# A change to a kernel

A Trainium2 kernel in raw Bass. Each change is traced through the code before it is run; then its result is given, and at the end why.

## The inputs

From the reference program:

~~~python
D_MODEL = 1024
BATCH = 1
SEQ = 512
DEPTH = 1
D_MIX = D_MODEL
D_POOL = D_MIX // 2
POOL_WINDOWS = (2, 4, 8, 16)
N_POOL_GROUPS = len(POOL_WINDOWS)
POOL_GROUP = D_POOL // N_POOL_GROUPS
D_SSM = D_MIX - D_POOL
SSM_GROUP = 16
N_SSM_GROUPS = D_SSM // SSM_GROUP
SSM_STATE = 64
N_DIR = 2
DT_MIN = 0.001
DT_MAX = 0.1
N_EXPERT_GROUPS = 4
EXPERTS_PER_GROUP = 8
TOP_K_IN_GROUP = 2
D_EXPERT = D_MODEL // 4
D_PLE = 256
RMS_EPS = 1e-6
kernel_name = 'hymba_pool_s5_hmoe_block'
F32 = jnp.float32
~~~

The reference program's inputs, by name, type and shape:

~~~text
x: float32 [1, 512, 1024]
p: float32 [1, 1, 512, 256]
g_mix: float32 [1, 1024]
w_in: float32 [1, 1024, 1024]
pool_w: float32 [1, 4, 128, 128]
pool_scale: float32 [1, 512]
ssm_a_re: float32 [1, 2, 32, 64]
ssm_a_im: float32 [1, 2, 32, 64]
ssm_log_dt: float32 [1, 2, 32]
ssm_b_re: float32 [1, 2, 32, 64, 16]
ssm_b_im: float32 [1, 2, 32, 64, 16]
ssm_c_re: float32 [1, 2, 32, 16, 64]
ssm_c_im: float32 [1, 2, 32, 16, 64]
ssm_d: float32 [1, 512]
glu_w: float32 [1, 512, 512]
glu_b: float32 [1, 512]
w_out: float32 [1, 1024, 1024]
g_ffn: float32 [1, 1024]
router_grp_w: float32 [1, 1024, 4]
router_grp_b: float32 [1, 4]
router_exp_w: float32 [1, 4, 1024, 8]
router_exp_b: float32 [1, 4, 8]
exp_w_gate: float32 [1, 4, 8, 1024, 256]
exp_w_up: float32 [1, 4, 8, 1024, 256]
exp_w_down: float32 [1, 4, 8, 256, 1024]
g_ple: float32 [1, 1024]
ple_gate_w: float32 [1, 1024, 1024]
ple_gate_b: float32 [1, 1024]
ple_proj_w: float32 [1, 256, 1024]
g_final: float32 [1024]
~~~

## The kernel

This version passes the check below. Parts that the changes do not touch are left out, as marked.

~~~python
from contextlib import ExitStack
import concourse.bass as bass
import numpy as np
from concourse import mybir
ALU = mybir.AluOpType
ACT = mybir.ActivationFunctionType
AX = mybir.AxisListType
F32 = mybir.dt.float32
I32 = mybir.dt.int32
P = 128
T = 512
DM = 1024
NT = T // P
KC = DM // P
DP = 512
WINDOWS = (2, 4, 8, 16)
PAD = 8
PW_ = T + 2 * PAD
G = 32
CH = 16
NS = 64
L = 8
NCH = T // L
GB = 8
NB = G // GB
NG = 4
NEG = 8
NE = NG * NEG
DE = 256
DPLE = 256
EPS = 1e-6
CAP = 64
ROUNDS = T // CAP
RING = 4
# ... lines 35 to 40 left out
EMPTY = 2 * T
def constants():
    ident = np.eye(P, dtype=np.float32)
    tri = np.triu(np.ones((P, P), np.float32), 1)
    ones = np.ones((P, P), np.float32)
    edge = np.ones((4, 2, PAD), np.float32)
    for i, w in enumerate(WINDOWS):
        for k in range(PAD):
            edge[i, 0, k] = w / (min(k - w // 2 + w, T) - max(k - w // 2, 0))
            t = T - PAD + k
            edge[i, 1, k] = w / (min(t - w // 2 + w, T) - max(t - w // 2, 0))
    edge = np.broadcast_to(edge.reshape(1, -1), (P, 64))
    number = np.broadcast_to(np.arange(NE, dtype=np.float32), (P, NE))
    lower = np.broadcast_to(np.arange(NEG, 0, -1).astype(np.float32), (P, NEG))
# ... lines 55 to 62 stand in the diff
    return bass.AP(t, p0 * width + off, [[width, p1 - p0]] + [list(d) for d in dims])
def dr(a, off, dims):
    return bass.AP(a.tensor, off, [list(d) for d in dims])
def least(eng, sem, value):
    if isinstance(value, int) and value <= 0:
        return
    eng.wait_ge(sem, value)
class Chain:
    def __init__(self, eng, sem):
        self.eng, self.sem, self.n = eng, sem, 0
    def do(self, ins):
        ins.then_inc(self.sem, 1)
        self.n += 1
        return self.n
    def settle(self):
        self.eng.wait_ge(self.sem, self.n)
def build(nc, A, out):
    ctx = ExitStack()
    with ctx:
        def sb(name, width, dt=F32):
            return ctx.enter_context(nc.sbuf_tensor(name, [P, width], dt))
        def sem(name):
            return ctx.enter_context(nc.semaphore(name))
        def scratch(name, shape, dt=F32):
            return nc.dram_tensor(name, shape, dt, kind="Internal").ap()
        ALL = (0, P)
        FWD, BWD = (0, NS), (NS, P)
        SLOT = 3 * KC * DE
        ring = sb("ring", RING * SLOT)
        h = sb("h", NT * DM)
        big = sb("big", KC * DM)
        ut = sb("ut", KC * T)
        moe = sb("moe", 6144)
        zbuf = sb("zbuf", NB * T + 4 * PW_)
        cst = sb("cst", C_END)
        rw = sb("rw", KC * (NG + NE))
        vec = sb("vec", 24 + 12)
        small = sb("small", 64 + 8 * G)
        rbias = sb("rbias", NG + NE)
        logit = sb("logit", NT * (NG + NE))
        tblw = sb("tblw", NE, I32)
# ... lines 104 to 107 left out
        flag = sb("flag", 1, I32)
        slot_i = sb("slot_i", 2 * NT, I32)
        pair_i = sb("pair_i", 2 * NT, I32)
        fill = sb("fill", P, I32)
        vrow = sb("vrow", P)
        bank = [ctx.enter_context(nc.psum_tensor(f"bank{k}", [P, 512], F32)) for k in range(8)]
        V_MIX, V_FFN, V_PLE, V_POOL, V_D, V_GLU = 0, 8, 16, 24, 28, 32
        S_SS, S_RS, S_EPS, S_W1, S_W2, S_SS2, S_RS2, S_SS3, S_RS3, S_SS4, S_RS4 = (
# ... lines 116 to 118 left out
        R_U = 9216
# ... lines 120 to 122 left out
        R_T = R_W + 2048
# ... lines 124 to 130 left out
        R_GLU = R_T
        R_Y = R_U
        R_YC = R_X
        R_ZG = R_X + 2048
# ... lines 135 to 137 left out
        M_WT, M_XO, M_XN = 0, 0, 0
        M_PT, M_PW = 4096, 4096 + 2 * PW_
        M_PPW, M_PIN, M_PPT = 0, 2048, 3072
        M_XT, M_HG, M_SG, M_HT, M_Y, M_XG = 0, 2048, 2176, 2432, 2688, 4096
        Z_SSM, Z_POOL = 0, NB * T
        Q = {}
        q = 0
        for name, n in (("gm", NT), ("d4", NT * 4), ("e4", NT * 4), ("gs", NT), ("gp", NT),
# ... lines 146 to 154 stand in the diff
        z_d = scratch("z_d", [P, G * NCH])
        y_d = scratch("y_d", [P, G * NCH])
        k_d = scratch("k_d", [G * CH, 15 * CH])
        v_d = scratch("v_d", [T, DM])
        tbl_d = scratch("tbl_d", [T * NE, 1], I32)
        pairs_d = scratch("pairs_d", [4 * T, DM // 2])
        ld_c, ld_small, ld_vec, ld_win0, ld_win1, ld_b, ld_craw, ld_poolw = (
            sem(n) for n in ("ld_c", "ld_small", "ld_vec", "ld_win0", "ld_win1", "ld_b", "ld_craw", "ld_poolw"))
# ... lines 163 to 169 stand in the diff
        xn_done, vec_done = sem("xn_done"), sem("vec_done")
        vec_ps, c_ps, c_done, lam_dt, lam_arg, lam_exp, lam_red, lam_sin, lam_done, lam_ps, lam_lane = (
            sem(n) for n in ("vec_ps", "c_ps", "c_done", "lam_dt", "lam_arg", "lam_exp", "lam_red", "lam_sin",
                             "lam_done", "lam_ps", "lam_lane"))
        pow_done, pin_done, pc_done = sem("pow_done"), sem("pin_done"), sem("pc_done")
        win_ps, zs_done, zs_stored = sem("win_ps"), sem("zs_done"), sem("zs_stored")
        u_ready = [sem(f"u_ready{m}") for m in range(NB)]
        yc_ready = [sem(f"yc_ready{m}") for m in range(NB)]
        w_built, wt_ps, wt_done, e_ps, e_done = (
            sem(n) for n in ("w_built", "wt_ps", "wt_done", "e_ps", "e_done"))
        cw_built, k_ps, k_done, k_stored, toep_ready, tu_done = (
            sem(n) for n in ("cw_built", "k_ps", "k_done", "k_stored", "toep_ready", "tu_done"))
        zp_ps, zp_done, diff_done, a_ps, a_done, wo0_ps, wo0_sb, wo0_done = (
            sem(n) for n in ("zp_ps", "zp_done", "diff_done", "a_ps", "a_done", "wo0_ps", "wo0_sb", "wo0_done"))
        scan_a, scan_b, xo_re, xo_im, y_ps, y_sb, y_stored = (
            sem(n) for n in ("scan_a", "scan_b", "xo_re", "xo_im", "y_ps", "y_sb", "y_stored"))
# ... lines 186 to 194 stand in the diff
        ys_stored = [sem(f"ys_stored{k}") for k in range(2)]
        gi_set, si_set = sem("gi_set"), sem("si_set")
        xT_ps, xT_sb, gu_ps, sg_sb, hg_sb, hT_ps, hT_sb, dn_ps, dn_sb = (
            sem(n) for n in ("xT_ps", "xT_sb", "gu_ps", "sg_sb", "hg_sb", "hT_ps", "hT_sb", "dn_ps", "dn_sb"))
        o_w, o_tbl, o_idx, o_xg, o_xT_ps, o_xT, o_gu, o_sg, o_hg, o_hT_ps, o_hT, o_dn, o_dn_sb, o_st, o_turn = (
            sem("o_" + n) for n in ("w", "tbl", "idx", "xg", "xT_ps", "xT", "gu", "sg", "hg", "hT_ps", "hT",
                                    "dn", "dn_sb", "st", "turn"))
        moe_done, eps_set = sem("moe_done"), sem("eps_set")
        ld_pairs = [sem(f"ld_pairs{t}") for t in range(NT)]
        comb, r_done, gate_ps, gate_in, gate_sb, gated, fin_done = (
            sem(n) for n in ("comb", "r_done", "gate_ps", "gate_in", "gate_sb", "gated", "fin_done"))
        stored = sem("stored")
        ident = at(cst, ALL, C_ID, [[1, P]])
        ident32 = at(cst, (0, 32), C_ID, [[1, 32]])
        K_BANKS = ((4, 5, 6), (7, 2, 3))
        E_YP, E_RN, E_SG, E_GF, E_BP, E_O = 0, 4096, 8192, 12288, 13312, 14336
# ... lines 211 to 220 left out
        def shift(i, u, d):
            return i + (u + d) // RING, (u + d) % RING
        def valid(i, u):
            return not isinstance(i, int) or 0 <= i < NE // RING
        def sweep(eng, step):
            for u in range(RING):
                step(0, u)
            with eng.Fori(1, NE // RING - 1) as i:
                for u in range(RING):
                    step(i, u)
            for u in range(RING):
# ... lines 232 to 243 stand in the diff
            sp.dma_start(cst[:, :], A["consts"]).then_inc(ld_c, 16)
            for t in range(NT):
                sp.dma_start(at(h, ALL, t * DM, [[1, DM]]), x_d[t * P:(t + 1) * P, :]).then_inc(ld_x[t], 16)
            for n, name in enumerate(("ssm_a_re", "ssm_a_im")):
                sp.dma_start(at(ring, (0, G), R_LAM + n * P, [[NS, 2], [1, NS]]),
                             dr(A[name], 0, [[NS, G], [G * NS, 2], [1, NS]])).then_inc(ld_small, 16)
            for d in range(2):
                sp.dma_start(at(ring, (0, G), R_LAM + 2 * P + d, [[1, 1]]),
                             dr(A["ssm_log_dt"], d * G, [[1, G], [1, 1]])).then_inc(ld_small, 16)
            for n, name in enumerate(("g_mix", "g_ffn", "g_ple")):
                sp.dma_start(at(vec, ALL, 8 * n, [[1, KC]]), dr(A[name], 0, [[KC, P], [1, KC]])).then_inc(ld_vec, 16)
# ... lines 255 to 313 left out
            sp.dma_start(at(ring, ALL, R_GLU, [[DP, 4], [1, DP]]),
                         dr(A["glu_w"], 0, [[DP, P], [P * DP, 4], [1, DP]])).then_inc(ld_glu, 16)
            sp.wait_ge(xo_re, 4)
            sp.wait_ge(xo_im, 4)
            for m in range(NB):
                sp.wait_ge(y_sb, m + 1)
                sp.dma_start(dr(y_d, m * T, [[G * NCH, P], [1, T]]),
                             at(ring, ALL, R_Y + m * T, [[1, T]])).then_inc(y_stored, 16)
                sp.wait_ge(y_stored, 16 * (m + 1))
                for g in range(GB):
# ... lines 324 to 338 stand in the diff
            sp.wait_ge(wo1_ps, 2 * NT)
            sp.dma_start(at(big, ALL, 0, [[1, KC * DM]]),
                         dr(A["ple_gate_w"], 0, [[KC * DM, P], [1, KC * DM]])).then_inc(ld_wple, 16)
            with sp.Fori(1, NE // RING) as i:
# ... lines 343 to 357 stand in the diff
            for t in range(NT):
                if t >= 2:
                    sp.wait_ge(comb, 2 * (t - 1))
                sp.dma_start(at(ring, ALL, E_YP + (t % 2) * 2 * DM, [[1, 2 * DM]]),
                             dr(pairs_d, t * P * 2 * DM, [[2 * DM, P], [1, 2 * DM]])).then_inc(ld_pairs[t], 16)
            sp.dma_start(at(ring, ALL, E_BP, [[1, DM]]),
                         dr(A["ple_gate_b"], 0, [[0, P], [1, DM]])).then_inc(ld_fin, 16)
            sp.dma_start(at(ring, ALL, E_GF, [[1, DM]]),
                         dr(A["g_final"], 0, [[0, P], [1, DM]])).then_inc(ld_fin, 16)
# ... lines 367 to 372 left out
        def _(act):
            def copy(o, i, signal):
                act.activation(o, i, ACT.Copy).then_inc(signal, 1)
# ... lines 376 to 487 left out
            act.wait_ge(d4_done, 1)
            act.activation(at(ut, ALL, Q["e4"], [[1, NT * 4]]), at(ut, ALL, Q["d4"], [[1, NT * 4]]), ACT.Exp
                           ).then_inc(ex_done, 1)
            act.wait_ge(df_done, 1)
            act.activation(at(ut, ALL, Q["ex"], [[1, NT]]), at(ut, ALL, Q["df"], [[1, NT]]), ACT.Exp
                           ).then_inc(ex_done, 1)
            act.wait_ge(ppt_ps, 1)
            for j in range(2):
                copy(at(moe, ALL, M_PPT + j * T, [[1, T]]), bank[1 + j][:, :], ppt_sb)
            act.wait_ge(v_stored, 16 * NT)
# ... lines 498 to 504 stand in the diff
                least(act, hg_sb, 2 * e)
                act.activation(at(moe, (0, CAP), M_SG, [[1, DE]]), at(bank[1 + u % 2], (0, CAP), 0, [[1, DE]]),
                               ACT.Silu).then_inc(sg_sb, 1)
            def y_out(i, u):
                if not valid(i, u):
                    return
                act.wait_ge(dn_ps, i * RING + u + 1)
                least(act, ys_stored[u % 2], i * 32 + 16 * (u // 2))
# ... lines 513 to 521 stand in the diff
                    with act.Fori(0, NE) as e:
                        turn = act.snap((r - 1) * NE + e + 1)
                        act.wait_ge(o_gu, turn)
                        act.activation(at(moe, (0, CAP), M_SG, [[1, DE]]), at(bank[1], (0, CAP), 0, [[1, DE]]),
                                       ACT.Silu).then_inc(o_sg, 1)
                        act.wait_ge(o_dn, turn)
                        copy(at(moe, ALL, M_Y, [[1, 512]]), bank[4][:, :], o_dn_sb)
# ... lines 529 to 548 left out
        def _(dve):
            own = Chain(dve, dve_step)
            def tt(o, a, b, op):
                return dve.tensor_tensor(o, a, b, op)
            def seq(ins):
                own.do(ins)
                own.settle()
# ... lines 556 to 606 left out
            for lo, n in ((1, 1), (1, 2), (1, 4)):
# ... lines 608 to 620 left out
                ins = tt(dst_i, dst_i, tmp_i, ALU.add)
# ... lines 622 to 708 left out
            def turned(t, count, gain, signal):
                dve.wait_ge(turned_ps, count)
                for n in range(2):
                    tt(at(ut, ALL, 4 * n * T + t * P, [[T, 4], [1, P]]), at(bank[2 * t + n], ALL, 0, [[P, 4], [1, P]]),
                       at(vec, ALL, gain + 4 * n, [[1, 4], [0, P]]), ALU.mult).then_inc(signal, 1)
# ... lines 714 to 727 left out
            def qv(name, dims, off=0):
                return at(ut, ALL, Q[name] + off, dims)
            def cv(off, dims):
                return at(cst, ALL, off, dims)
            def peak(o, i, op=ALU.max):
                seq(dve.tensor_reduce(o, i, AX.X, op))
            one, four, eight = [[1, NT]], [[4, NT], [1, 4]], [[NEG, NT], [1, NEG]]
# ... lines 735 to 747 left out
            def first_best(src, best, a, b, hot):
# ... lines 749 to 751 left out
                peak(qv(b, one), qv(a, eight))
                seq(tt(qv(hot, eight), qv(a, eight), qv(b, [[1, NT], [0, NEG]]), ALU.is_equal))
            first_best("sel", "m1", "q1", "q2", "oh1")
            seq(dve.scalar_tensor_tensor(qv("s2", eight), qv("oh1", eight), -3.0e38, qv("sel", eight),
                                         ALU.mult, ALU.add))
            first_best("s2", "m2", "q3", "q4", "oh2")
            tt(qv("df", one), qv("m2", one), qv("m1", one), ALU.subtract).then_inc(df_done, 1)
            for k in (1, 2):
# ... lines 760 to 790 stand in the diff
            def x_out(k, signal):
                for n in range(2):
                    tt(at(moe, ALL, M_XT + k * DM + n * 512, [[P, 4], [1, P]]), at(bank[n * 6], ALL, 0, [[P, 4], [1, P]]),
                       at(vec, ALL, V_FFN + 4 * n, [[1, 4], [0, P]]), ALU.mult).then_inc(signal, 1)
            def hidden(src, signal):
                for j in range(2):
                    tt(at(moe, (j * CAP, j * CAP + CAP), M_HG, [[1, P]]), at(moe, (0, CAP), M_SG + j, [[2, P]]),
                       at(src, (CAP, P), j, [[2, P]]), ALU.mult).then_inc(signal, 1)
            def x_step(i, u):
# ... lines 800 to 803 left out
                least(dve, gu_ps, e - 2)
                x_out(u // 2, xT_sb)
            def step(i, u):
                e = i * RING + u
                dve.wait_ge(sg_sb, e + 1)
                least(dve, hT_ps, e)
                hidden(bank[1 + u % 2], hg_sb)
                x_step(*shift(i, u, 1))
# ... lines 812 to 817 stand in the diff
            with dve.If(most(dve) > CAP):
                with dve.Fori(1, ROUNDS) as r:
                    with dve.Fori(0, NE) as e:
# ... lines 821 to 823 left out
                        tokens(at(gidx[0], ALL, 0, [[1, 1]]), at(tblw, ALL, e, [[1, 1]]), o_idx)
# ... lines 825 to 833 left out
            def combine(t):
                dve.wait_ge(ld_pairs[t], 16)
                hv = at(h, ALL, t * DM, [[1, DM]])
                for k, col in enumerate((S_W1, S_W2)):
                    dve.scalar_tensor_tensor(hv, at(ring, ALL, E_YP + (t % 2) * 2 * DM + k * DM, [[1, DM]]),
                                             at(small, ALL, col + t, [[1, 1]]), hv, ALU.mult, ALU.add
                                             ).then_inc(comb, 1)
                    dve.wait_ge(comb, 2 * t + k + 1)
            def rows(t):
                inverse(S_RS3 + t, 1, 2 + NT + t)
                normalise(ring, E_RN, t, S_RS3).then_inc(r_done, 1)
            def gate(n):
                dve.wait_ge(gate_ps, n + 1)
                sg, hv = at(ring, ALL, E_SG + n * 512, [[1, 512]]), at(h, ALL, n * 512, [[1, 512]])
                tt(sg, bank[n][:, :], at(ring, ALL, E_BP + n % 2 * 512, [[1, 512]]), ALU.add).then_inc(gate_in, 1)
                dve.wait_ge(gate_sb, n + 1)
                seq(tt(sg, sg, at(zbuf, ALL, n * 512, [[1, 512]]), ALU.mult))
                tt(hv, hv, sg, ALU.add).then_inc(gated, 1)
            def final(t):
                inverse(S_RS4 + t, 1, 2 + 2 * NT + t)
# ... lines 854 to 868 stand in the diff
        @block.gpsimd
        def _(pool):
            own = Chain(pool, pool_step)
            def seq(ins):
                own.do(ins)
                own.settle()
            own.do(pool.memset(at(gidx_all, ALL, NE // 2, [[1, 1]]), 0))
            seq(pool.memset(fill[:, :], EMPTY))
            pool.dma_start(dr(tbl_d, 0, [[P, P], [1, P]]), fill[:, :]).then_inc(tbl_filled, 16)
# ... lines 878 to 910 left out
            for i, w in enumerate(WINDOWS):
                pool.wait_ge(zp_done, i + 1)
                z = Z_POOL + i * PW_
                src, base, n, k = zbuf, z, 1, 0
                own.settle()
                while n < w:
                    width = PW_ - 2 * n + 1
                    dst = M_PT + k * PW_
                    seq(pool.tensor_tensor(at(moe, ALL, dst, [[1, width]]), at(src, ALL, base, [[1, width]]),
                                           at(src, ALL, base + n, [[1, width]]), ALU.add))
                    src, base, n, k = moe, dst, 2 * n, 1 - k
# ... lines 922 to 929 left out
                zi = at(zbuf, ALL, z + PAD, [[1, T]])
                pool.tensor_tensor(zi, at(moe, ALL, mean, [[1, T]]), zi, ALU.subtract).then_inc(diff_done, 1)
                pool.wait_ge(diff_done, i + 1)
            for n in range(2 * NT):
                pool.wait_ge(wo0_sb, n + 1)
                hv = at(h, ALL, n * 512, [[1, 512]])
                pool.tensor_tensor(hv, hv, at(moe, ALL, M_PT + (n % 2) * 512, [[1, 512]]), ALU.add
# ... lines 937 to 952 stand in the diff
            def rows_in(k, done):
                pool.indirect_dma_start(at(moe, ALL, M_XG + k * DM, [[1, DM]]), None, v_d,
                                        bass.IndirectOffsetOnAxis(ap=gidx[k][:, 0:1], axis=0),
                                        bounds_check=T - 1, oob_is_err=False).then_inc(done, 16)
            def rows_out(k, done):
                pool.indirect_dma_start(pairs, bass.IndirectOffsetOnAxis(ap=sidx[k][:, 0:1], axis=0),
                                        at(moe, ALL, M_Y + k * 512, [[1, 512]]), None,
                                        bounds_check=4 * T - 1, oob_is_err=False).then_inc(done, 16)
            def set_gather(pair, k):
                pool.tensor_copy(gidx[k][:, 0:1], at(gidx_all, ALL, pair, [[1, 1]])).then_inc(gi_set, 1)
# ... lines 963 to 976 left out
            def scatter(i, u):
                if not valid(i, u):
                    return
                e, k = i * RING + u, u % 2
                pool.wait_ge(si_set, e + 1)
                pool.wait_ge(dn_sb, e + 1)
                if not (isinstance(i, int) and e == NE - 1):
                    least(pool, ys_stored[1 - k], i * 32 + 16 * ((u + 1) // 2))
                    set_scatter(e + 1, 1 - k)
# ... lines 986 to 1004 stand in the diff
                        turn = pool.snap((r - 1) * NE + e + 1)
                        dma16 = pool.snap(turn * 16)
                        both = pool.snap(turn * 2)
                        place = pool.snap(r * (CAP * NE))
                        pool.wait_ge(o_turn, turn)
                        for k in range(2):
                            pool.dma_start(at(tblw, (k * CAP, (k + 1) * CAP), 0, [[1, NE]]),
                                           dr(tbl_d, place, [[NE, CAP], [1, NE]])).then_inc(o_tbl, 16)
# ... lines 1013 to 1024 left out
        def _(pe):
            def mm(o, a, b, start, stop, loose=False):
                return pe.matmul(o, a, b, start=start, stop=stop, skip_group_check=loose)
            def rv(off, n, parts=ALL):
                return at(ring, parts, off, [[1, n]])
            def win(m, dst, col):
                for j in range(KC):
                    last = mm(bank[dst][:, :], at(big, ALL, col + j * DP + m * P, [[1, P]]),
# ... lines 1033 to 1035 left out
            for t in range(NT):
                pe.wait_ge(xn_done, t + 1)
                for j in range(KC):
                    last = pe.transpose(bank[j][:, t * P:(t + 1) * P], at(moe, ALL, M_XN + t * DM + j * P, [[1, P]]),
# ... lines 1040 to 1043 left out
            for k, src in enumerate((12, 13, 14, 15)):
                last = pe.transpose(bank[7][:, k * G:(k + 1) * G], lam(src), ident32)
# ... lines 1046 to 1056 left out
            def end_states(b):
# ... lines 1058 to 1062 left out
                for ri in range(2):
                    for g in range(GB):
                        last = mm(bank[2 * (b % 2) + ri][:, g * NCH:(g + 1) * NCH],
# ... lines 1066 to 1068 left out
            def w_rows(b):
                for hb in range(2):
                    pe.wait_ge(w_built, 2 * b + hb + 1)
                    least(pe, wt_done, 2 * (2 * b + hb - 1))
                    for ri in range(2):
                        for g in range(4 * hb, 4 * hb + 4):
                            last = pe.transpose(bank[4 + 2 * ri + hb][:, (g % 4) * P:(g % 4 + 1) * P],
# ... lines 1076 to 1093 left out
            for hh in range(2):
                for i in range(4):
                    for q in range(4):
                        g = hh * 16 + 4 * i + q
                        rows = slice(32 * q, 32 * q + 32)
                        for dst, parts, slot, n in ((0, FWD, 1, 112), (1, BWD, 2, 112), (2, ALL, 0, 16)):
                            for k, (b_off, c_off) in enumerate(((R_BB, R_CW), (R_BBI, R_CWN))):
                                last = mm(bank[K_BANKS[hh][dst]][rows, i * n:(i + 1) * n], rv(b_off + g * CH, 32, parts),
# ... lines 1102 to 1109 left out
            for b in range(NB):
                for g in range(GB):
                    gg = b * GB + g
                    last = mm(bank[b][:, g * NCH:(g + 1) * NCH], rv(R_T + gg * P, P), rv(R_U + gg * NCH, NCH),
# ... lines 1114 to 1120 left out
            def wout(n, dst, chunks):
                t, half = n // 2, n % 2
                for c in chunks:
                    last = mm(bank[dst][:, :], at(ut, ALL, c * T + t * P, [[1, P]]),
# ... lines 1125 to 1133 left out
            for b in range(NB):
                pe.wait_ge(xo_re, 2 * (b // 2 + 1))
                pe.wait_ge(xo_im, 2 * (b // 2 + 1))
                for g in range(GB):
                    gg = b * GB + g
                    for ri, c_off in enumerate((R_CW, R_CWN)):
                        last = mm(bank[b][:, g * NCH:(g + 1) * NCH], rv(c_off + gg * 9 * CH + CH, P),
# ... lines 1141 to 1147 left out
            for m in range(NB):
                for c in range(NB):
                    pe.wait_ge(zg_done, c + 1)
                    last = mm(bank[4 + m][:, :], rv(R_GLU + c * DP + m * P, P), rv(R_ZG + c * T, T),
# ... lines 1152 to 1156 left out
            def turned(src, base, ready, t):
                pe.wait_ge(ready, t + 1)
                for j in range(KC):
                    last = pe.transpose(bank[2 * t + j // 4][:, (j % 4) * P:(j % 4 + 1) * P],
                                        at(src, ALL, base + t * DM + j * P, [[1, P]]), ident)
                last.then_inc(turned_ps, 1)
            def logits(t):
                pe.wait_ge(ut_done, KC + 2 * (t + 1))
                dst = bank[2 * t][:, 0:36]
                for j in range(KC):
                    mm(dst, at(ut, ALL, j * T + t * P, [[1, P]]), at(rw, ALL, j * 36, [[1, 36]]), j == 0, False)
                mm(dst, at(cst, (0, 1), C_ONE, [[1, P]]), at(rbias, (0, 1), 0, [[1, 36]]), False, True
                   ).then_inc(log_ps, 1)
            for step_t in range(NT + 2):
                if step_t < NT:
                    for n in (2 * step_t, 2 * step_t + 1):
                        wout(n, n, range(4, 8)).then_inc(wo1_ps, 1)
                if 0 <= step_t - 1 < NT:
                    turned(zbuf, 0, v_done, step_t - 1)
# ... lines 1176 to 1187 stand in the diff
                    last = pe.transpose(bank[1 + j][:, t * P:(t + 1) * P],
                                        at(moe, ALL, M_PIN + t * DPLE + j * P, [[1, P]]), ident)
            last.then_inc(ppt_ps, 1)
            pe.wait_ge(ppt_sb, 2)
            def proj(n):
# ... lines 1193 to 1199 stand in the diff
                proj(n)
            pe.wait_ge(pp_done, 2 * NT)
            def x_rows(k):
                for j in range(KC):
                    last = pe.transpose(bank[j // 4 * 6][:, (j % 4) * P:(j % 4 + 1) * P],
                                        at(moe, ALL, M_XG + k * DM + j * P, [[1, P]]), ident)
                return last
            def gate_up(k, odd, slot, dst):
                for j in range(KC):
                    for n in range(2):
                        last = mm(bank[dst][n * CAP:(n + 1) * CAP, 0:DE],
# ... lines 1211 to 1215 left out
            def down(k, slot, dst):
                for j in range(2):
                    for n in range(2):
                        last = mm(bank[dst][n * CAP:(n + 1) * CAP, :], at(moe, ALL, M_HT + k * P + j * CAP, [[1, CAP]]),
                                  rv(slot * SLOT + 2 * KC * DE + j * DM + n * 512, 512), j == 0, j == 1)
                return last
            def x_step(i, u):
                if not valid(i, u) or u % 2:
                    return
# ... lines 1225 to 1253 stand in the diff
                        turn = pe.snap((r - 1) * NE + e + 1)
                        twice = pe.snap(turn * 2)
                        dma16 = pe.snap(turn * 16)
# ... lines 1257 to 1260 left out
                        pe.wait_ge(o_w, dma48)
# ... lines 1262 to 1265 left out
                        down(0, 0, 4).then_inc(o_dn, 1)
# ... lines 1267 to 1269 left out
            def gate(n):
                t, half = n // 2, n % 2
                for j in range(KC):
                    last = mm(bank[n][:, :], at(ut, ALL, j * T + t * P, [[1, P]]), at(big, ALL, j * DM + half * 512, [[1, 512]]),
# ... lines 1274 to 1286 stand in the diff
        "ple_gate_w", "ple_gate_b", "ple_proj_w", "g_final"]
def kernel(**inputs):
    import concourse.bacc as _bacc
# ... lines 1290 to 1302 left out
~~~

## The check

Each version is built for the chip and then run in the instruction-level simulator with its race detector on. The run must end, and the outputs must be finite and agree with the reference within bounds. A version can fail by a data race, a semaphore race, a deadlock, NaN or inf, wrong values, a read of memory that it has not written, or a refusal by the build. The simulator fills memory that was never written with NaN and refuses most reads of bytes that still belong to an earlier tile.

## Change 1, to the kernel above

~~~diff
--- before.py
+++ after.py
@@ -55,8 +55,11 @@
     pair = (2 * (np.arange(NT)[None, :, None] * P + np.arange(P)[:, None, None])
             + np.arange(2)[None, None, :]).reshape(P, 2 * NT).astype(np.float32)
     half = (np.arange(P) // CAP).astype(np.float32)[:, None]
-    return np.ascontiguousarray(np.concatenate([ident, tri, ones, edge, number, lower, pair, half], 1), np.float32)
-C_ID, C_TRI, C_ONE, C_EDGE, C_NUM, C_LOW, C_PAIR, C_HALF, C_END = 0, 128, 256, 384, 448, 480, 488, 496, 497
+    place = np.broadcast_to((np.arange(P) % CAP).astype(np.float32), (P, P))
+    return np.ascontiguousarray(np.concatenate([ident, tri, ones, edge, number, lower, pair, half, place], 1),
+                                np.float32)
+C_ID, C_TRI, C_ONE, C_EDGE, C_NUM, C_LOW, C_PAIR, C_HALF, C_PLACE, C_END = (
+    0, 128, 256, 384, 448, 480, 488, 496, 497, 625)
 def at(t, parts, off, dims):
     p0, p1 = parts
     width = t.shape[1]
@@ -146,9 +149,9 @@
                         ("g1", NT * 4), ("g2", NT), ("goh", NT * 4), ("pr", NT * 32), ("sel", NT * 8),
                         ("m1", NT), ("q1", NT * 8), ("q2", NT), ("oh1", NT * 8), ("s2", NT * 8), ("m2", NT),
                         ("q3", NT * 8), ("q4", NT), ("oh2", NT * 8), ("df", NT), ("ex", NT), ("dn", NT),
-                        ("M1", NT * 32), ("M2", NT * 32), ("MS", NT * 32), ("rk", NT * 32), ("tot", 32),
-                        ("pa", NT * 32), ("pb", NT * 32), ("r1", NT), ("r2", NT), ("e1", NT), ("e2", NT),
-                        ("sf", 2 * NT), ("mx", 1)):
+                        ("M1", NT * 32), ("M2", NT * 32), ("MS", NT * 32), ("px", (NT + 1) * 32), ("oh", 2 * NT * 128),
+                        ("rh", 2 * NT * 32), ("pm", 2 * NT),
+                        ("pa", 2 * NT * 32), ("pb", 2 * NT * 32), ("r1", NT), ("r2", NT), ("e1", NT), ("e2", NT), ("mx", 1)):
             Q[name] = q
             q += n
         assert q <= 4096
@@ -163,7 +166,8 @@
         ld_x = [sem(f"ld_x{t}") for t in range(NT)]
         ld_wout0, ld_wout1, ld_glu, ld_ppw, ld_wple, ld_fin = (
             sem(n) for n in ("ld_wout0", "ld_wout1", "ld_glu", "ld_ppw", "ld_wple", "ld_fin"))
-        w_ready = [sem(f"w_ready{k}") for k in range(RING)]
+        gu_ready = [sem(f"gu_ready{k}") for k in range(RING)]
+        down_ready = [sem(f"down_ready{k}") for k in range(RING)]
         dve_step, pool_step = sem("dve_step"), sem("pool_step")
         ss_done, rms_root, rstd_done, turned_ps, ut_done = (
             sem(n) for n in ("ss_done", "rms_root", "rstd_done", "turned_ps", "ut_done"))
@@ -186,9 +190,9 @@
         yd_done, zg_done, glu_ps, gate_done, cat_done, wo1_ps, h_done = (
             sem(n) for n in ("yd_done", "zg_done", "glu_ps", "gate_done", "cat_done", "wo1_ps", "h_done"))
         v_done, v_stored, log_ps = sem("v_done"), sem("v_stored"), sem("log_ps")
-        d4_done, df_done, ex_done, mask_done, rank_ps, slot_done, tbl_filled, tbl_set, tbl_read, idx_done = (
-            sem(n) for n in ("d4_done", "df_done", "ex_done", "mask_done", "rank_ps", "slot_done",
-                             "tbl_filled", "tbl_set", "tbl_read", "idx_done"))
+        d4_done, df_done, ex_done, mask_done, rank_ps, place_done, tbl_ps, slot_done, tbl_filled, tbl_set, idx_done = (
+            sem(n) for n in ("d4_done", "df_done", "ex_done", "mask_done", "rank_ps", "place_done", "tbl_ps", "slot_done",
+                             "tbl_filled", "tbl_set", "idx_done"))
         ppt_ps, ppt_sb, pp_ps, pp_done = sem("ppt_ps"), sem("ppt_sb"), sem("pp_ps"), sem("pp_done")
         x_zero = sem("x_zero")
         xg_ready = [sem(f"xg_ready{k}") for k in range(2)]
@@ -232,12 +236,12 @@
                 step(NE // RING - 1, u)
         def most(eng):
             return eng.value_load(at(flag, (0, 1), 0, [[1, 1]]), min_val=0, max_val=T)
-        def load_expert(eng, e, slot, done):
-            base = slot * SLOT
+        def load_gate_up(eng, e, slot, done):
             for n, w in enumerate((wg_d, wu_d)):
-                eng.dma_start(at(ring, ALL, base + n * KC * DE, [[1, KC * DE]]),
+                eng.dma_start(at(ring, ALL, slot * SLOT + n * KC * DE, [[1, KC * DE]]),
                               w[e].rearrange("(p j) f -> p (j f)", p=P)).then_inc(done, 16)
-            eng.dma_start(at(ring, ALL, base + 2 * KC * DE, [[1, 2 * DM]]),
+        def load_down(eng, e, slot, done):
+            eng.dma_start(at(ring, ALL, slot * SLOT + 2 * KC * DE, [[1, 2 * DM]]),
                           wd_d[e].rearrange("(p j) d -> p (j d)", p=P)).then_inc(done, 16)
         @block.sync
         def _(sp):
@@ -324,15 +328,19 @@
                     sp.dma_start(at(ring, (CH * g, CH * g + CH), R_YC + m * T, [[NCH, L], [1, NCH]]),
                                  dr(y_d, (m * GB + g) * NCH, [[G * NCH, CH], [CH * G * NCH, L], [1, NCH]])
                                  ).then_inc(yc_ready[m], 16)
-            load_expert(sp, 0, 0, w_ready[0])
+            load_gate_up(sp, 0, 0, gu_ready[0])
+            load_down(sp, 0, 0, down_ready[0])
             sp.dma_start(at(moe, ALL, M_PIN, [[DPLE, NT], [1, DPLE]]),
                          dr(A["p"], 0, [[DPLE, P], [P * DPLE, NT], [1, DPLE]])).then_inc(ld_ppw, 16)
             sp.dma_start(at(moe, ALL, M_PPW, [[DM, 2], [1, DM]]),
                          dr(A["ple_proj_w"], 0, [[DM, P], [P * DM, 2], [1, DM]])).then_inc(ld_ppw, 16)
-            load_expert(sp, 1, 1, w_ready[1])
+            load_gate_up(sp, 1, 1, gu_ready[1])
+            load_down(sp, 1, 1, down_ready[1])
             sp.wait_ge(cat_done, NB)
-            load_expert(sp, 2, 2, w_ready[2])
-            load_expert(sp, 3, 3, w_ready[3])
+            load_gate_up(sp, 2, 2, gu_ready[2])
+            load_down(sp, 2, 2, down_ready[2])
+            load_gate_up(sp, 3, 3, gu_ready[3])
+            load_down(sp, 3, 3, down_ready[3])
             for t in range(NT):
                 sp.wait_ge(v_done, t + 1)
                 sp.dma_start(v_d[t * P:(t + 1) * P, :], at(zbuf, ALL, t * DM, [[1, DM]])).then_inc(v_stored, 16)
@@ -343,15 +351,18 @@
                 for u in range(RING):
                     e = sp.snap(i * RING + u)
                     free = sp.snap(i * RING + (u - RING + 1))
+                    sp.wait_ge(gu_ps, free)
+                    load_gate_up(sp, e, u, gu_ready[u])
                     sp.wait_ge(dn_ps, free)
-                    load_expert(sp, e, u, w_ready[u])
+                    load_down(sp, e, u, down_ready[u])
             with sp.If(most(sp) > CAP):
                 with sp.Fori(1, ROUNDS) as r:
                     with sp.Fori(0, NE) as e0:
                         e = sp.snap(e0 + 0)
                         turn = sp.snap((r - 1) * NE + e0 + 1)
                         sp.wait_ge(o_turn, turn)
-                        load_expert(sp, e, 0, o_w)
+                        load_gate_up(sp, e, 0, o_w)
+                        load_down(sp, e, 0, o_w)
             with sp.Else():
                 pass
             sp.wait_ge(moe_done, 1)
@@ -498,7 +509,7 @@
             act.wait_ge(turned_ps, 1 + NT)
             for n in range(2 * NT):
                 act.wait_ge(pp_ps, n + 1)
-                copy(at(zbuf, ALL, n * 512, [[1, 512]]), bank[3 + n % 4][:, :], pp_done)
+                copy(at(zbuf, ALL, n * 512, [[1, 512]]), bank[(3, 4, 5, 0)[n % 4]][:, :], pp_done)
             def silu(i, u):
                 e = i * RING + u
                 act.wait_ge(gu_ps, e + 1)
@@ -513,9 +524,8 @@
                 copy(at(moe, ALL, M_Y + (u % 2) * 512, [[1, 512]]), bank[4 + u % 2][:, :], dn_sb)
             def step(i, u):
                 silu(i, u)
-                y_out(*shift(i, u, -1))
+                y_out(i, u)
             sweep(act, step)
-            y_out(NE // RING - 1, RING - 1)
             with act.If(most(act) > CAP):
                 act.wait_ge(dn_sb, NE)
                 with act.Fori(1, ROUNDS) as r:
@@ -760,31 +770,37 @@
                 own.do(tt(qv(f"M{k}", tge), qv("goh", [[4, NT], [1, 4], [0, NEG]]),
                           qv(f"oh{k}", [[NEG, NT], [0, NG], [1, NEG]]), ALU.mult))
             own.settle()
-            tt(qv("MS", [[1, NT * NE]]), qv("M1", [[1, NT * NE]]), qv("M2", [[1, NT * NE]]), ALU.add
-               ).then_inc(mask_done, 1)
+            seq(tt(qv("MS", [[1, NT * NE]]), qv("M1", [[1, NT * NE]]), qv("M2", [[1, NT * NE]]), ALU.add))
+            own.do(dve.memset(qv("px", [[1, NE]]), 0.0))
+            seq(dve.tensor_copy(qv("px", [[1, NE]], NE), qv("MS", [[1, NE]])))
+            for t in range(1, NT):
+                ins = tt(qv("px", [[1, NE]], (t + 1) * NE), qv("px", [[1, NE]], t * NE), qv("MS", [[1, NE]], t * NE),
+                         ALU.add)
+                if t < NT - 1:
+                    seq(ins)
+                else:
+                    ins.then_inc(mask_done, 1)
+            own.do(dve.tensor_scalar(qv("pm", [[1, 2 * NT]]), cv(C_PAIR, [[1, 2 * NT]]), float(EMPTY), None,
+                                     ALU.subtract))
+            own.settle()
+            for k in (1, 2):
+                own.do(tt(qv("rh", [[NE, NT], [1, NE]], (k - 1) * NT * NE), qv(f"M{k}", [[NE, NT], [1, NE]]),
+                          qv("pm", [[2, NT], [0, NE]], k - 1), ALU.mult))
             dve.wait_ge(rank_ps, 1)
             te = [[NE, NT], [1, NE]]
             for k in (1, 2):
-                seq(tt(qv("pa", te), qv(f"M{k}", te), at(bank[7], ALL, 0, te), ALU.mult))
-                peak(qv(f"r{k}", one), qv("pa", te), ALU.add)
-                seq(tt(qv("pb", te), qv(f"M{k}", te), cv(C_NUM, [[0, NT], [1, NE]]), ALU.mult))
-                peak(qv(f"e{k}", one), qv("pb", te), ALU.add)
-                seq(dve.scalar_tensor_tensor(at(slot_i, ALL, k - 1, [[2, NT]]), qv(f"r{k}", one), float(NE),
-                                             qv(f"e{k}", one), ALU.mult, ALU.add))
-            dve.tensor_reduce(at(flag, ALL, 0, [[1, 1]]), at(bank[7], ALL, NT * NE, [[1, NE]]), AX.X, ALU.max
-                              ).then_inc(slot_done, 1)
+                own.do(tt(qv("pa", te, (k - 1) * NT * NE), qv(f"M{k}", te), at(bank[7], ALL, 0, te), ALU.mult))
+            own.settle()
+            peak(qv("r1", [[1, 2 * NT]]), qv("pa", [[NE, 2 * NT], [1, NE]]), ALU.add)
+            tt(qv("oh", [[P, 2 * NT], [1, P]]), cv(C_PLACE, [[0, 2 * NT], [1, P]]), qv("r1", [[1, 2 * NT], [0, P]]),
+               ALU.is_equal).then_inc(place_done, 1)
+            own.do(dve.tensor_reduce(at(flag, ALL, 0, [[1, 1]]), at(bank[7], ALL, NT * NE, [[1, NE]]), AX.X, ALU.max))
             def tokens(o, table, done):
                 dve.tensor_scalar(o, table, 1, None, ALU.logical_shift_right).then_inc(done, 1)
             def half_rows(o, table, done):
                 dve.tensor_scalar(o, table, 2.0, cv(C_HALF, [[1, 1]]), ALU.mult, ALU.add).then_inc(done, 1)
-            dve.wait_ge(ex_done, 2)
-            peak(qv("gs", one), qv("e4", four), ALU.add)
-            seq(dve.reciprocal(qv("gp", one), qv("gs", one)))
-            seq(dve.tensor_scalar(qv("dn", one), qv("ex", one), 1.0, None, ALU.add))
-            seq(dve.reciprocal(qv("dn", one), qv("dn", one)))
-            seq(tt(at(small, ALL, S_W1, one), qv("gp", one), qv("dn", one), ALU.mult))
-            seq(tt(at(small, ALL, S_W2, one), at(small, ALL, S_W1, one), qv("ex", one), ALU.mult))
-            dve.wait_ge(tbl_read, 32)
+            dve.wait_ge(tbl_ps, 1)
+            seq(dve.tensor_scalar(at(tblw, ALL, 0, [[1, NE]]), bank[6][:, 0:NE], float(EMPTY), None, ALU.add))
             for n, parts in enumerate(((0, CAP), (CAP, P))):
                 tokens(at(gidx_all, parts, 0, [[1, NE // 2]]), at(tblw, parts, n, [[2, NE // 2]]), idx_done)
             half_rows(at(sidx_all, ALL, 0, [[1, NE]]), at(tblw, ALL, 0, [[1, NE]]), idx_done)
@@ -812,6 +828,25 @@
                 dve.wait_ge(hT_ps, e + 1)
                 least(dve, dn_ps, e - 1)
                 dve.tensor_copy(at(moe, ALL, M_HT + (u % 2) * P, [[1, P]]), bank[3][:, 0:P]).then_inc(hT_sb, 1)
+            def weights_and_slots():
+                dve.wait_ge(ex_done, 2)
+                peak(qv("gs", one), qv("e4", four), ALU.add)
+                seq(dve.reciprocal(qv("gp", one), qv("gs", one)))
+                seq(dve.tensor_scalar(qv("dn", one), qv("ex", one), 1.0, None, ALU.add))
+                seq(dve.reciprocal(qv("dn", one), qv("dn", one)))
+                seq(tt(at(small, ALL, S_W1, one), qv("gp", one), qv("dn", one), ALU.mult))
+                seq(tt(at(small, ALL, S_W2, one), at(small, ALL, S_W1, one), qv("ex", one), ALU.mult))
+                for k in (1, 2):
+                    own.do(tt(qv("pb", te, (k - 1) * NT * NE), qv(f"M{k}", te), cv(C_NUM, [[0, NT], [1, NE]]),
+                              ALU.mult))
+                own.settle()
+                peak(qv("e1", [[1, 2 * NT]]), qv("pb", [[NE, 2 * NT], [1, NE]]), ALU.add)
+                for k in (1, 2):
+                    own.do(dve.scalar_tensor_tensor(at(slot_i, ALL, k - 1, [[2, NT]]), qv(f"r{k}", one), float(NE),
+                                                    qv(f"e{k}", one), ALU.mult, ALU.add))
+                own.settle()
+                dve.memset(qv("mx", [[1, 1]]), 0.0).then_inc(slot_done, 1)
+            weights_and_slots()
             dve.wait_ge(pp_ps, 2 * NT)
             x_step(0, 0)
             sweep(dve, step)
@@ -854,15 +889,19 @@
                 dve.scalar_tensor_tensor(at(ring, ALL, E_O + t * DM, [[1, DM]]), at(h, ALL, t * DM, [[1, DM]]),
                                          at(small, ALL, S_RS4 + t, [[1, 1]]), at(ring, ALL, E_GF, [[1, DM]]),
                                          ALU.mult, ALU.mult).then_inc(fin_done, 1)
-            for step_t in range(NT + 2):
-                if step_t < NT:
-                    combine(step_t)
-                if 0 <= step_t - 1 < NT:
-                    rows(step_t - 1)
-                if 0 <= step_t - 2 < NT:
-                    turned(step_t - 2, 1 + NT + step_t - 1, V_PLE, ut_done)
+            def turned_g_ple(t):
+                turned(t, 1 + NT + t + 1, V_PLE, ut_done)
+            for t in range(2):
+                combine(t)
+                rows(t)
+                turned_g_ple(t)
+            for t in range(2, NT):
+                combine(t)
+                rows(t)
             dve.wait_ge(ld_fin, 32)
             for t in range(NT):
+                if t + 2 < NT:
+                    turned_g_ple(t + 2)
                 gate(2 * t)
                 gate(2 * t + 1)
                 final(t)
@@ -937,16 +976,8 @@
                                    ).then_inc(wo0_done, 1)
             pool.wait_ge(wo0_done, 2 * NT)
             own.do(pool.memset(at(moe, ALL, M_XG, [[1, 2 * DM]]), 0.0))
-            pool.wait_ge(slot_done, 1)
             pool.wait_ge(tbl_filled, 16)
             own.settle()
-            for c in range(2 * NT):
-                pool.indirect_dma_start(tbl_d, bass.IndirectOffsetOnAxis(ap=slot_i[:, c:c + 1], axis=0),
-                                        pair_i[:, c:c + 1], None).then_inc(tbl_set, 16)
-            pool.wait_ge(tbl_set, 16 * 2 * NT)
-            for k in range(2):
-                pool.dma_start(at(tblw, (k * CAP, (k + 1) * CAP), 0, [[1, NE]]),
-                               dr(tbl_d, 0, [[NE, CAP], [1, NE]])).then_inc(tbl_read, 16)
             pool.wait_ge(idx_done, 3)
             pool.wait_ge(v_stored, 16 * NT)
             pairs = pairs_d
@@ -986,19 +1017,23 @@
                 rows_out(k, ys_stored[k])
             def step(i, u):
                 gather(*shift(i, u, 3))
-                scatter(*shift(i, u, -1))
+                scatter(i, u)
             set_gather(0, 0)
             set_scatter(0, 0)
             gather(0, 0)
             gather(0, 2)
             sweep(pool, step)
-            scatter(NE // RING - 1, RING - 1)
             for k in range(2):
                 pool.wait_ge(ys_stored[k], 16 * NE // 2)
             def note(k):
                 return pool.tensor_tensor(at(fill, (0, 1), 4 + k, [[1, 1]]), at(fill, (0, 1), 0, [[1, 1]]),
                                           at(fill, (0, 1), 1, [[1, 1]]), ALU.add)
             with pool.If(most(pool) > CAP):
+                pool.wait_ge(slot_done, 1)
+                for c in range(2 * NT):
+                    pool.indirect_dma_start(tbl_d, bass.IndirectOffsetOnAxis(ap=slot_i[:, c:c + 1], axis=0),
+                                            pair_i[:, c:c + 1], None).then_inc(tbl_set, 16)
+                pool.wait_ge(tbl_set, 16 * 2 * NT)
                 note(3).then_inc(o_turn, 1)
                 with pool.Fori(1, ROUNDS) as r:
                     with pool.Fori(0, NE) as e:
@@ -1176,12 +1211,15 @@
                 if 0 <= step_t - 2 < NT:
                     logits(step_t - 2)
             pe.wait_ge(mask_done, 1)
-            for t in range(NT + 1):
-                dst = bank[7][:, t * NE:(t + 1) * NE]
-                for k in range(min(t + 1, NT)):
-                    last = mm(dst, at(cst, ALL, C_TRI if k == t else C_ONE, [[1, P]]),
-                              at(ut, ALL, Q["MS"] + k * NE, [[1, NE]]), k == 0, k == min(t, NT - 1))
-            last.then_inc(rank_ps, 1)
+            mm(bank[7][:, 0:NT * NE], at(cst, ALL, C_TRI, [[1, P]]), at(ut, ALL, Q["MS"], [[1, NT * NE]]),
+               True, False, True)
+            mm(bank[7][:, 0:(NT + 1) * NE], at(cst, ALL, C_ONE, [[1, P]]), at(ut, ALL, Q["px"], [[1, (NT + 1) * NE]]),
+               False, True, True).then_inc(rank_ps, 1)
+            pe.wait_ge(place_done, 1)
+            for n in range(2 * NT):
+                last = mm(bank[6][:, 0:NE], at(ut, ALL, Q["oh"] + n * P, [[1, P]]), at(ut, ALL, Q["rh"] + n * NE, [[1, NE]]),
+                          n == 0, n == 2 * NT - 1)
+            last.then_inc(tbl_ps, 1)
             pe.wait_ge(ld_ppw, 32)
             for t in range(NT):
                 for j in range(2):
@@ -1193,7 +1231,7 @@
                 t, half = n // 2, n % 2
                 least(pe, pp_done, n - 3)
                 for j in range(2):
-                    last = mm(bank[3 + n % 4][:, :], at(moe, ALL, M_PPT + j * T + t * P, [[1, P]]),
+                    last = mm(bank[(3, 4, 5, 0)[n % 4]][:, :], at(moe, ALL, M_PPT + j * T + t * P, [[1, P]]),
                               at(moe, ALL, M_PPW + j * DM + half * 512, [[1, 512]]), j == 0, j == 1)
                 last.then_inc(pp_ps, 1)
             for n in range(2 * NT):
@@ -1225,29 +1263,23 @@
                 pe.wait_ge(xg_ready[u // 2], (i + 1) * 16)
                 least(pe, xT_sb, i * 4 + u)
                 x_rows(u // 2).then_inc(xT_ps, 1)
-            def down_step(i, u):
-                if not valid(i, u):
-                    return
-                e = i * RING + u
-                pe.wait_ge(hT_sb, e + 1)
-                least(pe, dn_sb, e - 1)
-                down(u % 2, u, 4 + u % 2).then_inc(dn_ps, 1)
             def step(i, u):
                 e = i * RING + u
                 pe.wait_ge(xT_sb, i * 4 + (2 if u < 2 else 4))
-                pe.wait_ge(w_ready[u], (i + 1) * 48)
+                pe.wait_ge(gu_ready[u], (i + 1) * 32)
                 least(pe, hg_sb, 2 * (e - 1))
                 gate_up(u // 2, u % 2, u, 1 + u % 2).then_inc(gu_ps, 1)
                 x_step(*shift(i, u, 1))
-                down_step(*shift(i, u, -1))
                 pe.wait_ge(hg_sb, 2 * e + 2)
                 least(pe, hT_sb, e)
                 h_rows().then_inc(hT_ps, 1)
-            pe.wait_ge(log_ps, NT)
-            pe.wait_ge(slot_done, 1)
+                pe.wait_ge(hT_sb, e + 1)
+                pe.wait_ge(down_ready[u], (i + 1) * 16)
+                least(pe, dn_sb, e - 1)
+                down(u % 2, u, 4 + u % 2).then_inc(dn_ps, 1)
             x_step(0, 0)
             sweep(pe, step)
-            down_step(NE // RING - 1, RING - 1)
+            pe.wait_ge(slot_done, 1)
             with pe.If(most(pe) > CAP):
                 with pe.Fori(1, ROUNDS) as r:
                     with pe.Fori(0, NE) as e:
@@ -1274,13 +1306,14 @@
                               j == 0, j == KC - 1)
                 last.then_inc(gate_ps, 1)
             pe.wait_ge(ld_wple, 16)
-            for step_t in range(NT + 1):
-                if step_t < NT:
-                    turned(ring, E_RN, r_done, step_t)
-                if step_t >= 1:
-                    pe.wait_ge(ut_done, KC + 2 * NT + 2 * step_t)
-                    gate(2 * step_t - 2)
-                    gate(2 * step_t - 1)
+            turned(ring, E_RN, r_done, 0)
+            turned(ring, E_RN, r_done, 1)
+            for t in range(NT):
+                pe.wait_ge(ut_done, KC + 2 * NT + 2 * (t + 1))
+                gate(2 * t)
+                gate(2 * t + 1)
+                if t + 2 < NT:
+                    turned(ring, E_RN, r_done, t + 2)
 _INS = ["x", "p", "g_mix", "w_in", "pool_w", "pool_scale", "ssm_a_re", "ssm_a_im", "ssm_log_dt", "ssm_b_re",
         "ssm_b_im", "ssm_c_re", "ssm_c_im", "ssm_d", "glu_w", "glu_b", "w_out", "g_ffn", "router_grp_w",
         "router_grp_b", "router_exp_w", "router_exp_b", "exp_w_gate", "exp_w_up", "exp_w_down", "g_ple",
~~~

### Trace

1. Hunks, in order.
- `constants()` gains `place` (128 columns), so `cst` goes from 497 to 625 columns.
- The `Q` overlay on `ut` loses rk, tot and sf. It gains px, oh, rh and pm, and pa/pb are doubled.
- `w_ready` becomes `gu_ready` and `down_ready`; `tbl_read` gives way to `place_done` and `tbl_ps`.
- The weight load is split in SP's preload, sweep and overflow path.
- Proj banks become (3,4,5,0) on PE and ACT.
- `y_out`, `scatter` and `down` move into the same step.
- DVE builds prefix `px`, one-hots `oh` and values `rh`, and reads the table from bank 6. `weights_and_slots` comes later.
- Pool's table scatter moves into the overflow branch.
- PE ranks with two matmuls in bank 7 and builds the table in bank 6.
- The final phase is reordered on DVE and PE.

2. Space. Printed SBUF tensors in bytes: ring 98304, h 16384, big 32768, ut 16384, moe 24576, zbuf 16640 give 205056. Then cst 2500, rw 1152, vec 144, small 1280, rbias 144, logit 576, tblw 128, flag 4, slot_i 32, pair_i 32, fill 512, vrow 512 give 212072. The index tiles in lines 104 to 107 are left out; gidx_all, sidx_all, gidx and sidx by their use need about 212 more, so about 212284. Rounding small tensors to 32 bytes adds some 230. The Trainium skill's SBUF page gives about 208 KiB usable, 212992. It fits, with a few hundred bytes spare, and part of the sum is unseen.

3. `Q` total. Up to `dn`: 44+196+108+80 = 428. M1, M2, MS: 812. px 160: 972. oh 1024: 1996. rh 256: 2252. pm 8, pa 256, pb 256: 2772. The rest is 17: 2789, under 4096. Does growth to column 2789 hit `logits(3)`, still reading `ut`? The masks are batched over NT and need all four logits, hence every `log_ps` matmul complete. px and oh come later still.

4. Prefix. px0 = 0 and px1 = MS0 are written. t=1 gives px2 = px1+MS1, settled; t=2 gives px3, settled; t=3 gives px4 and increments `mask_done`. PE's `wait_ge(mask_done, 1)` therefore covers all of px and MS.

5. Bank 7. The first matmul (start) writes columns 0:128 with TRI·MS. The second (no start) writes 0:160 with ONES·px. Do columns 128:160 add onto leftovers from `turned`? The skill's PSUM page says `first_mm` clears the bits of the whole 2 KiB bank over the quadrants written, so those columns overwrite while 0:128 accumulate. Columns 128:160 hold ONES·px4, the totals that `flag` reduces. Output is 160 fp32, within one bank.

6. Table values. `pm = pair - 1024`, settled. `rh` block (k-1)*4+t is M_k times pm column 2t+k-1, matching the `pair` layout. `peak(qv("r1", 8))` fills r1 and r2, adjacent in `Q`, from pa blocks in the same order. `oh[n]` compares m%64 with r. Matmul n sums token by token: row m, column e receives pair-1024 where rank is m%64, else 0; adding 1024 gives the pair or EMPTY. Rank 64 or more matches nothing, as round 0 requires. Both partition halves carry the same table, as the removed DMAs gave. EMPTY>>1 = 512 exceeds T-1, and 2048 exceeds 4T-1 = 2047, so both are skipped. All values are integers up to 1024, exact in fp32.

7. Ordering of these. Both `rh` ops precede `own.settle()` before `peak`, thus before `place_done`. The `is_equal` takes two SBUF inputs over all partitions, legal on VectorE. Bank 6 was last read by DVE for logits, before `mask_done`. DVE waits `tbl_ps`, writes tblw through `seq`, then derives indices with three `idx_done` increments. The `flag` reduce is inside that settle too.

8. Who reads `flag` and when? Pool follows `idx_done`; PE follows `xg_ready` and also `slot_done`; ACT follows `gu_ps`; SP follows `dn_ps`. Each chain starts after the settle. `slot_i` is settled before the memset that raises `slot_done`, and Pool waits on it inside the branch. The writer of `pair_i` is in left-out lines; only the overflow branch reads it.

9. Banks of proj. n=3 uses bank 0, n=7 again after `pp_done` 4. Bank 0 held logits(0), consumed before `mask_done`. `x_rows` writes banks 0 and 6: it follows `pp_done` 8, and `xg_ready` comes after DVE's bank 6 read through `idx_done` and the gather. That closes the possible collision of TensorE and VectorE on bank 6.

10. Weights. At i=1,u=0: e=4, free=1. `gu_ps >= 1` means gate_up(0) completed; `dn_ps >= 1` means down(0) completed. At i=7,u=3: e=31, free=28, expert 27 finished. PE waits 32(i+1) for two DMAs and 16(i+1) for one. Can a later load supply an earlier count? Slot u's next load is issued only after PE passed the earlier wait. Overflow still adds 48 to `o_w`.

11. Expert cycle, e=0: gate_up, PE x_step for u=1 returns (odd), wait hg 2, h_rows, wait hT 1, wait down_ready 16, down. ACT: silu(0), then y_out waits `dn_ps` 1. DVE's hT copy waits for nothing of ACT after silu. e=1: PE issues x_rows for expert 2, gathered at the prologue into buffer 1, before waiting hg 4; DVE issues hidden, then x_out. No cycle. Middle e=6 (i=1,u=2): down waits `dn_sb >= 5`, so expert 4 has left bank 4; ACT waits ys_stored[0] >= 48, experts 0, 2, 4. M_HT: DVE waits `dn_ps >= 5`. Last e=31: Pool skips set_scatter because i is an int and e is NE-1.

12. Does Pool's blocking starve gathers? The gather for expert 4 is called in Pool's step 1, after scatter(0) needing `dn_sb` 1. PE needs that gather in step 3, by which time down(0) is long issued. The body of `gather` is left out and unchanged.

13. `weights_and_slots` waits `ex_done` 2; ACT's exps depend on `d4_done` and `df_done` only, both earlier. `te` is defined. Weights settle before `combine`.

14. Final phase. `turned_g_ple(t)` waits 6+t, the same count as before. PE: turned 0, turned 1, gates 0-1 after `ut_done` for t=0, turned 2, gates 2-3, turned 3, gates 4-7. DVE finishes rows 0-3, then turned(2): PE reaches it without needing any DVE gate. Gate banks n = 2t, 2t+1 are written after DVE read their transposes. ut columns for different t are disjoint. One doubt stays: rows(0) now precedes combine(1). If ACT's left-out order squares t=1 before taking root t=0, DVE would stall. Those lines are not shown; a per-t order there works.

15. Semaphores grow by five; the printed names come to roughly 160, of the 256 on the core, of which some are reserved.

16. Weighing. No printed line yields a certain fault. Riskiest new access: the no-start matmul over 160 columns of bank 7, closed by the start matmul before it clearing the whole bank. Remaining doubts are the narrow SBUF margin and ACT's unseen order in the last phase. The forecast is a pass.

Verdict before the run: it passes the check (chance of passing: 82 in 100).

### Result

The version passed the check.

## Why change 1 passed

A near version failed with a data race:

~~~text
PsumBankConflict: PSUM bank conflict (core 0): PE WRITE(bank6) and the earlier DVE READ(bank6) both use PSUM bank 6, partitions 0-31, and nothing orders them: the earlier instruction is DVE instruction #439 and engine PE is only synchronized with DVE instructions through #437.
Prior Instruction I-1337 : DVE TensorScalarPtr wait:S[tbl_ps]>=1 out=[dt.int32@tblw_set:[[32, 128], [1, 32]]] in=[dt.float32@bank6_set:[[512, 128], [1, 32]], 1024] op0=AluOpType.add reverse0=False op1=AluOpType.bypass reverse1=False apply_transpose=False is_tensor_scalar_addr=False is_scalar_tensor_tensor=False is_tensor_tensor_scan=False negate_second_output=False  update:S[dve_step]++1
[cut]
~~~

From that version to this one:

~~~diff
--- before.py
+++ after.py
@@ -510,5 +510,5 @@
             for n in range(2 * NT):
                 act.wait_ge(pp_ps, n + 1)
-                copy(at(zbuf, ALL, n * 512, [[1, 512]]), bank[3 + n % 4][:, :], pp_done)
+                copy(at(zbuf, ALL, n * 512, [[1, 512]]), bank[(3, 4, 5, 0)[n % 4]][:, :], pp_done)
             def silu(i, u):
                 e = i * RING + u
@@ -1232,5 +1232,5 @@
                 least(pe, pp_done, n - 3)
                 for j in range(2):
-                    last = mm(bank[3 + n % 4][:, :], at(moe, ALL, M_PPT + j * T + t * P, [[1, P]]),
+                    last = mm(bank[(3, 4, 5, 0)[n % 4]][:, :], at(moe, ALL, M_PPT + j * T + t * P, [[1, P]]),
                               at(moe, ALL, M_PPW + j * DM + half * 512, [[1, 512]]), j == 0, j == 1)
                 last.then_inc(pp_ps, 1)
~~~

The table now comes out of PSUM: PE builds it in bank 6 and DVE reads it with `dve.tensor_scalar(at(tblw, ALL, 0, [[1, NE]]), bank[6][:, 0:NE], ...)` after `tbl_ps`. PE goes straight on to `proj`, whose only printed waits are on `ld_ppw`, `ppt_sb` and `pp_done`; none comes from DVE after `place_done`.

In the near version `bank[3 + n % 4]` gives bank 6 at n=3 and n=7. The message names exactly that DVE read and a PE write of bank 6, with PE synchronized only through DVE #437, likely the `place_done` producer. The PE instruction is not shown; it is likely the first matmul of n=3.

The tuple `(3, 4, 5, 0)` on PE and ACT keeps proj off bank 6. The next printed PE write there is `x_rows`, behind `xg_ready`; Pool gathers only after `pool.wait_ge(idx_done, 3)`, and DVE raises `idx_done` after its settled bank 6 read. Bank 0 is free at n=3: its logits reads likely precede `mask_done`, though those lines are left out.

The rule is in the message and in the Trainium skill's PSUM page: two engines on one bank and quadrant must be ordered. The page adds that the hardware raises an error and reads go wrong. Before the change, the table reached `tblw` by DMA, so bank 6 had no such late reader.

The trace in hindsight. The forecast was right. Step 9 decided it: it moved n=3 to bank 0 and closed bank 6 through `idx_done` and the gather. It did not say that the old `3 + n % 4` would hit the table read, and step 16 ranked the bank 7 accumulation as the riskiest access instead.

The sum in step 2 recounts: the printed SBUF tensors come to 212072 bytes. The estimate of 212284 adds index tiles whose declarations are left out.

Step 7 on the logits reads, step 12 on `gather` and step 14 on ACT's square and root order rested on left-out lines. The pass settles the space doubt of step 2 and, for the simulator, the stall doubt of step 14.

To carry over. When a change makes another engine read a PSUM bank late, list every later PE write to that bank, rotating indices such as `3 + n % 4` included, and find for each the wait that follows that read.
